# A change to a kernel

A Trainium2 kernel in Tile for eight cores. Each change is traced through the code before it is run; then its result is given, and at the end why.

## The inputs

From the reference program:

~~~python
D_MODEL = 1024
BATCH = 1
SEQ = 1024
DEPTH = 2
GRID_W = 64
CTX_LEN = 256
N_MIXERS = 2
N_HEADS = 16
N_KV_HEADS = 4
HEAD_DIM = D_MODEL // N_HEADS
GQA_GROUP = N_HEADS // N_KV_HEADS
Q_DIM = N_HEADS * HEAD_DIM
KV_DIM = N_KV_HEADS * HEAD_DIM
ROPE_AXIS_DIM = HEAD_DIM // 2
ROPE_THETA = 10000.0
ATTN_SCALE = HEAD_DIM ** -0.5
Q_BLOCK = 128
FOURIER_GROUPS = 4
N_GROUPS = 4
EXPERTS_PER_GROUP = 8
N_EXPERTS = N_GROUPS * EXPERTS_PER_GROUP
TOP_K_IN_GROUP = 2
D_EXPERT = D_MODEL // 2
MOE_BLOCK = 128
N_ATTN_LAYERS = (DEPTH + N_MIXERS - 1) // N_MIXERS
N_FOURIER_LAYERS = DEPTH // N_MIXERS
EPS = 1e-6
kernel_name = 'hybrid_attn_fourier_hmoe_dit'
_drawn_inputs = setup_float32
def setup_float32(seed: int = 0) -> dict:
    key = jax.random.key(0)
    ks = jax.random.split(key, 21)
    nrm = lambda k, shape, s: jax.random.normal(k, shape, jnp.float32) * s
    return {
        'x': nrm(ks[0], (BATCH, SEQ, D_MODEL), 1.0),
        'c': nrm(ks[1], (BATCH, D_MODEL), 1.0),
        'ctx': nrm(ks[2], (BATCH, CTX_LEN, D_MODEL), 1.0),
        'c_ctx': nrm(ks[3], (D_MODEL,), 1.0),
        'w_mod': nrm(ks[4], (DEPTH, D_MODEL, 6 * D_MODEL), 0.5 * D_MODEL ** -0.5),
        'b_mod': nrm(ks[5], (DEPTH, 6 * D_MODEL), 0.02),
        'norm_mix': 1.0 + nrm(ks[6], (DEPTH, D_MODEL), 0.02),
        'norm_ffn': 1.0 + nrm(ks[7], (DEPTH, D_MODEL), 0.02),
        'attn_w_qkv': nrm(ks[8], (N_ATTN_LAYERS, D_MODEL, Q_DIM + 2 * KV_DIM), D_MODEL ** -0.5),
        'attn_q_norm': 1.0 + nrm(ks[9], (N_ATTN_LAYERS, HEAD_DIM), 0.02),
        'attn_k_norm': 1.0 + nrm(ks[10], (N_ATTN_LAYERS, HEAD_DIM), 0.02),
        'attn_w_o': nrm(ks[11], (N_ATTN_LAYERS, Q_DIM, D_MODEL), Q_DIM ** -0.5),
        'fourier_w_o': nrm(ks[12], (N_FOURIER_LAYERS, D_MODEL, D_MODEL), D_MODEL ** -0.5),
        'moe_w_rg': nrm(ks[13], (DEPTH, D_MODEL, N_GROUPS), D_MODEL ** -0.5),
        'moe_b_rg': nrm(ks[14], (DEPTH, N_GROUPS), 0.01),
        'moe_w_re': nrm(ks[15], (DEPTH, D_MODEL, N_EXPERTS), D_MODEL ** -0.5),
        'moe_b_re': nrm(ks[16], (DEPTH, N_EXPERTS), 0.01),
        'moe_w1': nrm(ks[17], (DEPTH, N_EXPERTS, D_MODEL, D_EXPERT), D_MODEL ** -0.5),
        'moe_w3': nrm(ks[18], (DEPTH, N_EXPERTS, D_MODEL, D_EXPERT), D_MODEL ** -0.5),
        'moe_w2': nrm(ks[19], (DEPTH, N_EXPERTS, D_EXPERT, D_MODEL), D_EXPERT ** -0.5),
        'final_norm': 1.0 + nrm(ks[20], (D_MODEL,), 0.02),
    }
def setup_float32(seed=0):
    import zlib
    import numpy as np
    out = dict(_drawn_inputs(seed))
    spreads = {}
    factors = {'ctx': 5.332,
     'norm_mix': 7.958,
     'norm_ffn': 3.563,
     'attn_q_norm': 8.0,
     'attn_k_norm': 8.0,
     'moe_b_rg': 6.341,
     'moe_b_re': 6.064,
     'final_norm': 2.953}
    for name, (base, spread) in spreads.items():
        noise = np.random.default_rng([zlib.crc32(name.encode()), seed]).standard_normal(out[name].shape)
        drawn = base * np.exp(spread * noise) if base else spread * noise
        out[name] = __import__('jax').numpy.asarray(drawn.astype(out[name].dtype))
    for name, factor in factors.items():
        out[name] = (out[name] * factor).astype(out[name].dtype)
    return out
def setup_inputs():
    return {k: jnp.asarray(v).astype(jnp.bfloat16) for k, v in setup_float32(0).items()}
~~~

## The kernel

This version passes the check below. Parts that the changes do not touch are left out, as marked.

~~~python
import contextlib
import math
import numpy as np
import concourse.bass as bass
from concourse import mybir
BF = mybir.dt.bfloat16
F16 = mybir.dt.float16
F32 = mybir.dt.float32
I32 = mybir.dt.int32
ALU = mybir.AluOpType
ACT = mybir.ActivationFunctionType
AX = mybir.AxisListType
# ... lines 13 to 30 left out
def _dft_tables():
    n = np.arange(1024)
    a = 2 * np.pi * (np.outer(n, n) % 1024) / 1024
    cs = np.stack([np.cos(a).reshape(1024, 8, 128), -np.sin(a).reshape(1024, 8, 128)], 2) / 32.0
    d = np.arange(256)
    b = 2 * np.pi * (np.outer(d, d) % 256) / 256
    cd = np.stack([np.cos(b), np.sin(b)], 1) / 16.0
    return cs.reshape(1024, 8, 256).astype(np.float16), cd.astype(np.float16)
def kernel(tc, ins, outs):
# ... lines 40 to 56 left out
    small = tc.sbuf_pool(name="small", bufs=4)
    dram = tc.tile_pool(name="dram", bufs=1, space=bass.MemoryType.DRAM)
# ... lines 59 to 65 stand in the diff
        def wtile(name, pool=None):
            return (pool or wpool).tile([128, 4096], BF, name=name, tag="w")
        chain = [None]
        def dep(i, j, sync):
            tc.add_manual_dep(i.ins, j.ins.name, mybir.DependencyInfo(
                mybir.DependencyClass.Sync if sync else mybir.DependencyClass.NoSync,
                mybir.DependencyReason.DATA), reason="order")
        def ld(dst, src, gate=None):
            i = nc.sync.dma_start(out=dst, in_=src)
            if chain[0] is not None:
                dep(i, chain[0], False)
            if gate is not None:
                dep(i, gate, True)
            chain[0] = i
            return i
        def load_wmod(l, gate=None):
            a = wtile("wmA%d" % l)
            b = wtile("wmB%d" % l)
            v = ins["w_mod"][l].rearrange("(k p) n -> p k n", p=128)
            av = a[:].rearrange("p (k n) -> p k n", k=8)
            bv = b[:, 0:2048].rearrange("p (k n) -> p k n", k=8)
            ld(av, v[:, :, 0:512], gate)
            ld(bv, v[:, :, 512:768])
            return av, bv
        def load_kn(src, c0, name, gate=None):
            t = wtile(name)
            v = t[:].rearrange("p (k n) -> p k n", k=8)
            ld(v, src.rearrange("(k p) n -> p k n", p=128)[:, :, c0:c0 + 512], gate)
# ... lines 94 to 101 left out
        ld(cr[8:16, :], ins["c_ctx"][:].rearrange("(k p) -> k p", p=128))
        identf = const.tile([128, 128], F32, name="identf")
# ... lines 104 to 116 stand in the diff
        gqk = const.tile([128, 2, 64], BF, name="gqk")
        ld(gqk[:, 0, :], ins["attn_q_norm"][0, :].partition_broadcast(128))
        ld(gqk[:, 1, :], ins["attn_k_norm"][0, :].partition_broadcast(128))
        wm1 = [None, None]
        def load_wm1(part):
            t = wtile("wm%d1" % part)
            c0, n = (0, 512) if part == 0 else (512, 256)
# ... lines 124 to 130 stand in the diff
            ld(dc[:], dc_d[bass.ds(pid_sp, 1), :].rearrange("a b -> (a b)").partition_broadcast(128))
            for l in range(2):
# ... lines 133 to 141 left out
        ident = const.tile([128, 128], F16, name="ident")
        nc.vector.tensor_copy(ident[:], identf[:])
# ... lines 144 to 147 left out
        ones16 = const.tile([128, 128], F16, name="ones16")
        nc.vector.memset(ones16[:], 1.0)
# ... lines 150 to 163 left out
        zero16 = const.tile([128, 512], F16, name="zero16")
        nc.gpsimd.memset(zero16[:], 0.0)
# ... lines 166 to 175 left out
        nc.scalar.activation(ex[:], ex[:], ACT.Exp)
# ... lines 177 to 183 left out
        schl = const.tile([128, 2, 2, 8], F16, name="schl")
        gcb = const.tile([128, 44], F32, name="gcb")
        gcol = gcb[:, 0:32].rearrange("p (a l k) -> p a l k", a=2, l=2)
        def columns(psum):
            ps = psum.tile([128, 2, 16], F16, name="ps_sc", tag="mod", bufs=1)
            for i in range(2):
                nc.tensor.transpose(ps[:, i, :], srow[:, i, :], ident[0:16, 0:16])
            nc.vector.tensor_copy(schl[:].rearrange("p a c k -> p (a c k)"), ps[:].rearrange("p a c -> p (a c)"))
            ps = psum.tile([128, 44], BF, name="ps_gc", tag="mod", bufs=1)
            nc.tensor.transpose(ps[:], gr[:], identb[0:44, 0:44])
            nc.vector.tensor_copy(gcb[:], ps[:])
        def ada(l, wm, psum):
            ps = psum.tile([128, 6, 2, 2], F32, name="ps_mod", tag="mod", bufs=1)
            for m in range(6):
# ... lines 198 to 204 stand in the diff
                                    gcb[:, 32 + 6 * l:38 + 6 * l].unsqueeze(2).to_broadcast([128, 6, 2]), op=ALU.add)
            nc.vector.tensor_tensor(res[:], res[:], ps[:, :, 1, :], op=ALU.add)
            with tc.collective(replica_groups=GROUPS, shared_outs=[modT[l][:]], sems=1) as cc:
                (recv,) = cc.sems
# ... lines 209 to 214 stand in the diff
            t = const.tile([128, 8], F32, name=name)
            i = nc.vector.scalar_tensor_tensor(t[:], mcol(l, row, 1 + 3 * kind), 1.0, gcol[:, kind, l, :],
                                               op0=ALU.add, op1=ALU.mult)
            return (t, i) if both else t
        def mod_rows(l, psum):
            ps = psum.tile([128, 128], F32, name="ps_row", tag="mod", bufs=1)
# ... lines 221 to 233 left out
        def rstd_small(ss, P, n, name):
            r = sm([128, n], F32, name + "_r")
            nc.gpsimd.tensor_scalar(ss, ss, EPS, None, op0=ALU.add)
            nc.gpsimd.tensor_tensor(r[:P], ss, neghalf[:P, 0:n], op=ALU.pow)
            return r
        def rstd_of(src, P, name):
            junk = f16t("junk")
            ss = sm([128, 1], F32, name + "_ss")
            nc.scalar.activation(junk[:P], src, ACT.Square, scale=1.0 / 32, accum_out=ss[:P])
            return rstd_small(ss[:P], P, 1, name)
        def rstd_halves(src, name):
            ss = sm([128, 2], F32, name + "_ss")
            for b in range(2):
                junk = tmp.tile([128, 512], F16, name="junkh", tag="junkh", bufs=1)
                nc.scalar.activation(junk[:], src[:, b * 512:(b + 1) * 512], ACT.Square, scale=1.0 / 32,
# ... lines 249 to 254 left out
        def warm(psum, n, after):
            ps = psum.tile([128, 512], F32, name="ps_warm", tag="warm", bufs=1)
            for i in range(n):
                m = nc.tensor.matmul(ps[:], ones16[:], zero16[:, 0:512], start=True, stop=True, skip_group_check=True)
                if i == 0:
                    dep(m, after, True)
        def transpose8(psum, src, P, dst, on_act, tag="tr", bufs=2):
            ps = psum.tile([128, 8, 128], F16, name="ps_tr", tag=tag, bufs=bufs)
            for k in range(8):
                nc.tensor.transpose(ps[:, k, 0:P], src[:P, k * 128:(k + 1) * 128], ident[:P, :P])
            if on_act:
                nc.scalar.copy(dst, ps[:, :, 0:P])
            else:
                nc.vector.tensor_copy(dst, ps[:, :, 0:P])
        def prep_moe(l, psum):
# ... lines 270 to 272 left out
            wf = small.tile([128, 8, 36], F32, name="wf32", bufs=1)
            nc.vector.tensor_tensor(wf[:], wr[:], a[:].unsqueeze(2).to_broadcast([128, 8, 36]), op=ALU.mult)
            whl = const.tile([128, 8, 2, 36], F16, name="whl%d" % l)
            nc.vector.tensor_copy(whl[:, :, 0, :], wf[:])
            nc.vector.tensor_tensor(whl[:, :, 1, :], wf[:], whl[:, :, 0, :], op=ALU.subtract)
# ... lines 278 to 280 left out
            ps = psum.tile([1, 36], F32, name="ps_rb", tag="mod", bufs=1)
# ... lines 282 to 291 left out
        attn = tc.sbuf_pool(name="attn", bufs=1)
        with attn as attn:
            with tc.sbuf_pool(name="start", bufs=1) as st, tc.psum_pool(name="psA", bufs=1) as psA:
                rx = rstd_of(xt[:], 128, "rx")
# ... lines 296 to 301 stand in the diff
                dg = st.tile([128, 160], F32, name="dg")
                nc.vector.memset(dg[:], 0.0)
                nc.vector.tensor_scalar(dg[:, 0:128], identf[:], rx[:], None, op0=ALU.mult)
                nc.vector.tensor_scalar(dg[0:32, 128:160], identf[0:32, 0:32], rc[0:32], None, op0=ALU.mult)
# ... lines 306 to 316 stand in the diff
                        kk = b * 4 + k
                        nc.tensor.transpose(pst[:, k, 0:128], xt[:, kk * 128:(kk + 1) * 128], identb[:])
# ... lines 319 to 324 stand in the diff
                    Sg = const.tile([128, 64], F32, name="S%d" % i)
# ... lines 326 to 331 left out
                    tabs.append((C, Sg))
# ... lines 333 to 338 stand in the diff
                bx = mcol(0, 0, 0)
                bc = mcol(0, 1, 0)
                hT = st.tile([128, 8, 160], F16, name="hT")
                lT = st.tile([128, 8, 160], F16, name="lT")
                for (c0, c1, a, b) in ((0, 128, ax, bx), (128, 160, ac, bc)):
                    for k in range(8):
                        if c0 and k % 2:
                            nc.gpsimd.tensor_scalar(XT[:, k, c0:c1], XT[:, k, c0:c1], a[:, k:k + 1], b[:, k:k + 1],
                                                    op0=ALU.mult, op1=ALU.add)
                        elif k % 4 < 2 or c0:
                            nc.vector.tensor_scalar(XT[:, k, c0:c1], XT[:, k, c0:c1], a[:, k:k + 1], b[:, k:k + 1],
                                                    op0=ALU.mult, op1=ALU.add)
                        else:
                            nc.scalar.activation(XT[:, k, c0:c1], XT[:, k, c0:c1], ACT.Identity,
                                                 bias=b[:, k:k + 1], scale=a[:, k:k + 1])
                    for half in range(2):
# ... lines 355 to 360 stand in the diff
                vcs = st.tile([32, 4, 130], F16, name="vcs")
                nc.gpsimd.memset(vs[:], 1.0)
                nc.gpsimd.memset(vcs[:], 1.0)
                def rope_steps(sv3, dst, P, H, C, Sg, name, pool):
                    dv3 = dst[:P].rearrange("p (h d) -> p h d", h=H)
                    t2 = pool.tile([128, H * 64], F32, name="t2" + name, tag="t2", bufs=1)
                    nc.vector.tensor_tensor(dv3, sv3, C[:P].unsqueeze(1).to_broadcast([P, H, 64]), op=ALU.mult)
                    yield
                    for a in range(2):
                        for hf in range(2):
                            o0 = a * 32 + hf * 16
                            i0 = a * 32 + (1 - hf) * 16
                            nc.vector.tensor_tensor(
                                t2[:P].rearrange("p (h d) -> p h d", h=H)[:, :, o0:o0 + 16],
                                sv3[:, :, i0:i0 + 16],
                                Sg[:P, o0:o0 + 16].unsqueeze(1).to_broadcast([P, H, 16]), op=ALU.mult)
                    yield
                    nc.vector.tensor_tensor(dst[:P], dst[:P], t2[:P], op=ALU.add)
                def rope_apply(*args):
                    for _ in rope_steps(*args, st):
                        pass
                def kv(P, off, vdst, kdst, ropek):
                    ps = psA.tile([128, 512], F32, name="ps_kv", tag="kv", bufs=2)
                    for i, t in enumerate((hT, lT)):
                        for k in range(8):
# ... lines 386 to 397 stand in the diff
                    else:
                        nc.vector.tensor_tensor(kn3, kp.rearrange("p (h d) -> p h d", h=4),
# ... lines 400 to 406 stand in the diff
                    nc.vector.tensor_copy(kd[:P, :, 0, :], k3v)
                    nc.vector.tensor_tensor(kd[:P, :, 1, :], k3v, kd[:P, :, 0, :], op=ALU.subtract)
                    pst = psA.tile([128, 8, 128], F16, name="ps_tr", tag="tr", bufs=2)
                    for h in range(4):
                        nc.tensor.transpose(pst[:, h, 0:P], kd[:P, h].rearrange("p a d -> p (a d)"), ident[:P, :P])
                    nc.vector.tensor_copy(kdst[:], pst[:, 0:4, 0:P])
                    nc.vector.tensor_tensor(vdst[:P, :, 66:130], vp, vdst[:P, :, 0:64], op=ALU.subtract)
                kv(128, 0, vs, ks, True)
                kv(32, 128, vcs, kcs, False)
                with tc.collective(replica_groups=GROUPS, shared_outs=[kall[:], kctx[:], vall[:], vcd[:]], sems=2) as cc:
                    rk, rv = cc.sems
                    cc.remote_dma_broadcast_einops(vall[:], vs[:].rearrange("p h f -> p (h f)"),
                                                   remote_sem=rv, repeat="R p f -> S p R f")
                    cc.remote_dma_broadcast_einops(kall[:].rearrange("p r h t -> p r (h t)"),
                                                   ks[:].rearrange("p h t -> p (h t)"),
                                                   remote_sem=rk, repeat="R p f -> S p R f")
                    cc.remote_dma_broadcast_einops(kctx[:].rearrange("p r h t -> p r (h t)"),
                                                   kcs[:].rearrange("p h t -> p (h t)"),
                                                   remote_sem=rk, repeat="R p f -> S p R f")
                    cc.remote_dma_broadcast_einops(vcd[:], vcs[:].rearrange("p h f -> p (h f)"),
# ... lines 427 to 432 stand in the diff
                qsc = const.tile([128, 16], F32, name="qsc")
                nqsc = const.tile([128, 16], F32, name="nqsc")
                qsrc = []
                for b, wq in enumerate((wq0, wq1)):
                    psq = psA.tile([128, 512], F32, name="ps_q", tag="q", bufs=2)
# ... lines 438 to 442 left out
                def q_half(b, src, pool, psum, tag, bufs):
                    h8 = slice(b * 8, b * 8 + 8)
                    qsq = pool.tile([128, 512], F32, name="qsq", tag="t2", bufs=1)
                    nc.scalar.activation(qsq[:], src, ACT.Square, scale=0.125)
                    qss = sm([128, 8], F32, "qss")
                    nc.vector.tensor_reduce(qss[:], qsq[:].rearrange("p (h d) -> p h d", h=8), AX.X, ALU.add)
                    nc.vector.tensor_scalar(qss[:], qss[:], EPS, None, op0=ALU.add)
                    nc.gpsimd.tensor_tensor(qsc[:, h8], qss[:], neghalf[:, 0:8], op=ALU.pow)
                    yield
                    q32 = pool.tile([128, 512], F32, name="q32", tag="q32", bufs=1)
                    for _ in rope_steps(src.rearrange("p (h d) -> p h d", h=8), q32, 128, 8, tabs[0][0], tabs[0][1],
                                        "q", pool):
                        yield
                    qd = pool.tile([128, 2, 8, 2, 64], F16, name="qd", tag="qd", bufs=1)
                    q3 = q32[:].rearrange("p (h d) -> p h d", h=8)
                    nc.scalar.copy(qd[:, 0], q3.unsqueeze(2).to_broadcast([128, 8, 2, 64]))
                    yield
                    nc.vector.tensor_tensor(qd[:, 1, :, 0, :], q3, qd[:, 0, :, 0, :], op=ALU.subtract)
                    qdc = nc.vector.tensor_copy(qd[:, 1, :, 1, :], qd[:, 1, :, 0, :])
# ... lines 462 to 468 stand in the diff
                            nc.scalar.copy(qT[:, h8, hl, :], pst[:])
                        yield
                    qm = nc.vector.tensor_scalar(qsc[:, h8], qsc[:, h8], 0.125, None, op0=ALU.mult)
                    dep(qm, qdc, False)
                    nc.vector.tensor_scalar(nqsc[:, h8], qsc[:, h8], -1.0, None, op0=ALU.mult)
                q1s = f32t("q1s")[:, 0:512]
                gen = q_half(0, qsrc[0][:], st, psA, "tr", 2)
                next(gen)
                nc.scalar.copy(q1s, qsrc[1][:])
                for _ in gen:
                    pass
                ada(1, wm1, psA)
                wo = [load_kn(ins["attn_w_o"][0], 0, "wo0", gate=vld)]
                wo.append(load_kn(ins["attn_w_o"][0], 512, "wo1"))
# ... lines 483 to 485 left out
                for l in range(2):
                    ld(sendb[l][:].rearrange("a b -> (a b)").rearrange("(p r f) -> p r f", p=128, r=8),
                       zero16[:].unsqueeze(1).to_broadcast([128, 8, 512]))
            MOEW = ("moe_w1", "moe_w3", "moe_w2")
            ew0 = [[load_expert_part(0, g, nm) for nm in MOEW] for g in range(3)]
# ... lines 491 to 518 stand in the diff
                        if half:
                            nc.scalar.copy(PT[:, 5:10, :], pst[:, 0:5, :])
                        else:
                            nc.vector.tensor_copy(PT[:, 0:5, :], pst[:, 0:5, :])
# ... lines 523 to 536 stand in the diff
                        nc.vector.tensor_tensor(on[:, h - 3:h + 1, :], po[:, :, 0:64],
                                                rec[:].unsqueeze(2).to_broadcast([128, 4, 64]), op=ALU.mult)
            x1 = keep.tile([128, 1024], F32, name="x1", tag="xr", bufs=2)
            with tc.psum_pool(reuse_waits="tile", name="psC", bufs=1) as psC:
                mp1 = prep_moe(1, psC)
                mod_rows(1, psC)
                o_hi = f16t("o_hi")
                o_lo = f16t("o_lo")
                oT = f16t("oT")
                olT = f16t("olT")
                oTv = oT[:].rearrange("p (k t) -> p k t", k=8)
                olTv = olT[:].rearrange("p (k t) -> p k t", k=8)
                for q in range(4):
                    s = slice(q * 256, q * 256 + 256)
                    nc.scalar.copy(o_hi[:, s], ont[:, s])
                    nc.vector.tensor_tensor(o_lo[:, s], ont[:, s], o_hi[:, s], op=ALU.subtract)
                transpose8(psC, o_hi, 128, oTv, False)
                transpose8(psC, o_lo, 128, olTv, True)
                for b in range(2):
# ... lines 556 to 566 stand in the diff
            hi = f16t("hi_m")
            lo = f16t("lo_m")
            for b in range(2):
                s = slice(b * 512, b * 512 + 512)
                nc.scalar.activation(hi[:, s], xin[:, s], ACT.Copy, scale=r[:])
                nc.vector.scalar_tensor_tensor(lo[:, s], xin[:, s], r[:], hi[:, s], op0=ALU.mult, op1=ALU.subtract)
            with tc.sbuf_pool(reuse_waits="tile", name="moe%d" % l, bufs=1) as mp:
# ... lines 574 to 580 left out
                with tc.collective(replica_groups=GROUPS, shared_outs=[hd[l][:], rr[:]], sems=2) as cc, \
                        tc.psum_pool(reuse_waits="tile", name="psR%d" % l, bufs=1) as psR:
                    cc.remote_dma_broadcast_einops(hd[l][:], hi[:], remote_sem=cc.sems[0], repeat="R p f -> S (R p) f")
                    hTt = f16t("hT_m")
                    lTt = f16t("lT_m")
                    hT = hTt[:].rearrange("p (k t) -> p k t", k=8)
# ... lines 587 to 599 stand in the diff
                        for k in range(8):
                            nc.tensor.matmul(pl[:], t[:, k, :], whl[:, k].rearrange("p a n -> p (a n)"),
# ... lines 602 to 606 left out
                    nc.vector.reduce_max(gm[:], lg[:, 0:4], axis=AX.X)
# ... lines 608 to 610 left out
                    nc.scalar.activation(d4[:], d4[:], ACT.Exp, accum_out=pg[:])
# ... lines 612 to 617 left out
                    nc.vector.tensor_reduce(ls[:], le[:].rearrange("p g j -> p j g"), AX.X, ALU.add)
# ... lines 619 to 623 left out
                    nc.scalar.activation(e2[:], d2[:], ACT.Exp)
# ... lines 625 to 641 left out
                    cc.remote_dma_broadcast_einops(rr[:].rearrange("p r a g -> p r (a g)"),
                                                   rt[:].rearrange("p r a g -> p r (a g)"),
                                                   remote_sem=cc.sems[1], rearrange="R p S f -> S p R f")
# ... lines 645 to 649 left out
                    nc.vector.tensor_reduce(mh[:, 32:40], rr[:, :, 0, :], AX.X, ALU.max)
# ... lines 651 to 659 left out
                                                op=ALU.add)
                    pp = psR.tile([128, 40], F32, name="pp", tag="pp", bufs=1)
# ... lines 662 to 667 stand in the diff
                    tv = sm([128, 8, 4, 4], F16, "tv")
                    nc.vector.tensor_copy(tv[:, :, :, 0], tid[:].unsqueeze(2).to_broadcast([128, 8, 4]))
                    nc.vector.tensor_tensor(tv[:, :, :, 1],
                                            pp[:, 32:40].unsqueeze(2).to_broadcast([128, 8, 4]),
                                            r64[:].unsqueeze(2).to_broadcast([128, 8, 4]), op=ALU.add)
                    nc.vector.tensor_copy(tv[:, :, :, 2], rr[:, :, 1, :])
                    nc.vector.tensor_tensor(tv[:, :, :, 3], rr[:, :, 1, :], tv[:, :, :, 2], op=ALU.subtract)
                    ppo = sm([128, 8], F32, "ppo")
                    nc.vector.tensor_copy(ppo[:], pp[:, 32:40])
                    pi = psR.tile([128, 4, 4], F32, name="pi", tag="pi", bufs=1)
                    for g in range(4):
# ... lines 679 to 686 stand in the diff
                        nc.vector.tensor_copy(gl[:], pi[:, g, 3:4])
                        nc.vector.tensor_tensor(gate[:, g:g + 1], pi[:, g, 2:3], gl[:], op=ALU.add)
                        xg = mp.tile([128, 1024], F16, name="xg%d" % g)
                        gd = nc.gpsimd.indirect_dma_start(xg[:], None, hd[l][:],
                                                     bass.IndirectOffsetOnAxis(ap=idx[:, g, 0:1], axis=0))
# ... lines 692 to 696 left out
                def bookkeeping(psE):
                    fv = mp.tile([128, 2], F32, name="fv")
                    nc.vector.tensor_reduce(fv[:, 0:1], pm[:].rearrange("p r g -> p (r g)"), AX.X, ALU.max)
                    rk = mp.tile([128, 8], F32, name="rk")
                    nc.vector.scalar_tensor_tensor(rk[:], ppo[:], 1.0, mh[:, 32:40], op0=ALU.add, op1=ALU.mult)
                    nc.vector.tensor_reduce(fv[:, 1:2], rk[:], AX.X, ALU.max)
# ... lines 703 to 706 left out
                    nc.tensor.matmul(pfl[:], ff[:], ones16[:, 0:1], start=True, stop=True)
                    fl = mp.tile([1, 1], F32, name="fl")
                    nc.vector.tensor_copy(fl[:], pfl[:])
                    with tc.collective(replica_groups=GROUPS, shared_outs=[flr[:]], sems=1) as cf:
                        cf.remote_dma_broadcast_einops(flr[:], fl[:], remote_sem=cf.sems[0], repeat="R p f -> S p (R f)")
                        cf.wait_inc(cf.sems[0], 16, acquire=[flr[:]])
                    fm = mp.tile([1, 1], F32, name="fm")
                    nc.vector.tensor_reduce(fm[:], flr[:], AX.X, ALU.max)
# ... lines 715 to 727 left out
                    nc.vector.tensor_reduce(ofs[:], of[:], AX.X, ALU.add)
                    nc.vector.tensor_scalar(ofs[:], ofs[:], 511.0, None, op0=ALU.min)
                    nc.vector.tensor_copy(oi[:], ofs[:])
                with tc.psum_pool(reuse_waits="tile", name="psE%d" % l, bufs=1) as psE:
                    for g in range(4):
                        w1, w3, w2 = ew[g]
                        xT = mp.tile([128, 8, 128], F16, name="xT", tag="xT", bufs=2)
                        for b in range(2):
                            pst = psE.tile([128, 4, 128], F16, name="ps_tr", tag="tr", bufs=2)
                            for k in range(4):
                                nc.tensor.transpose(pst[:, k, :], xgs[g][:, (b * 4 + k) * 128:(b * 4 + k + 1) * 128], ident[:])
                            for k in range(4):
                                kk = b * 4 + k
                                if b:
                                    nc.scalar.activation(xT[:, kk, :], pst[:, k, :], ACT.Identity,
                                                         bias=shc[:, kk:kk + 1], scale=acl[:, kk:kk + 1])
                                else:
                                    nc.vector.tensor_scalar(xT[:, kk, :], pst[:, k, :], acl[:, kk:kk + 1],
                                                            shc[:, kk:kk + 1], op0=ALU.mult, op1=ALU.add)
# ... lines 747 to 765 left out
                            py = psE.tile([128, 512], F32, name="py", tag="py", bufs=2)
# ... lines 767 to 775 left out
                with tc.If(rv > 0):
                    with tc.psum_pool(name="psX%d" % l, bufs=1) as psX, tc.sbuf_pool(name="fb%d" % l, bufs=1) as fb:
# ... lines 778 to 787 left out
                        with tc.For_i(0, 32) as e:
# ... lines 789 to 795 left out
                            for m in range(4):
# ... lines 797 to 812 left out
                                for b in range(2):
                                    nc.tensor.matmul(py[:, b * 512:(b + 1) * 512], hm[:], wb[:, b * 512:(b + 1) * 512],
                                                     start=(m == 0), stop=(m == 3), skip_group_check=True)
                            for b in range(2):
                                s = slice(b * 512, b * 512 + 512)
# ... lines 818 to 820 left out
                with tc.collective(replica_groups=GROUPS, shared_outs=[recvb[l][:]], sems=1) as cc:
                    (recv,) = cc.sems
                    cc.remote_dma_broadcast_einops(recvb[l][:], sendb[l][:], remote_sem=recv,
                                                   rearrange="R (S p) f -> S (R p) f")
                    cc.wait_inc(recv, 16, acquire=[recvb[l][:]])
                ys = []
                for i in range(2):
                    yy = f16t("yy%d" % i)
                    gd = nc.gpsimd.indirect_dma_start(yy[:], None, recvb[l][:],
                                                      bass.IndirectOffsetOnAxis(ap=oi[:, i:i + 1], axis=0))
                    ys.append(yy)
                after(4, gd)
                t = f32t("ysum")
                nc.vector.scalar_tensor_tensor(t[:], ys[0][:], fs[:], xin[:], op0=ALU.mult, op1=ALU.add)
                for b in range(2):
                    s = slice(b * 512, b * 512 + 512)
                    nc.vector.scalar_tensor_tensor(xout[:, s], ys[1][:, s], fs[:], t[:, s], op0=ALU.mult, op1=ALU.add)
        with tc.sbuf_pool(reuse_waits="tile", name="w2pool", bufs=1) as w2pool:
# ... lines 839 to 841 left out
            wf = []
            ew1 = []
            rows = {}
            todo = [(g, nm) for g in range(3) for nm in MOEW]
            def more(n, gate=None):
                for _ in range(n):
# ... lines 848 to 851 left out
            def after0(g, gate):
                if g == 0:
                    wf.append(load_kn(ins["fourier_w_o"][0], 0, "wf0"))
                    wf.append(load_kn(ins["fourier_w_o"][0], 512, "wf1"))
                elif g == 1:
                    rows["g11"] = row_load(1, 2, "g11")
# ... lines 858 to 871 left out
            with tc.sbuf_pool(reuse_waits="tile", name="four", bufs=1) as fp, tc.psum_pool(reuse_waits="tile", name="psF", bufs=1) as psF:
                a1 = acol(1, 0, 0, "a1")
                b1s = const.tile([128, 8], F32, name="b1s")
                nc.vector.tensor_scalar(b1s[:], mcol(1, 0, 0), dc[:], None, op0=ALU.mult)
# ... lines 876 to 882 stand in the diff
                    cc.remote_dma_broadcast_einops(H[:], hi[:], remote_sem=recv, repeat="R p f -> S p R f")
# ... lines 884 to 886 left out
                for d in range(8):
                    pg = psF.tile([128, 256], F32, name="pg", tag="pg", bufs=2)
                    for k in range(8):
                        nc.tensor.matmul(pg[:], H[:, k, d * 128:(d + 1) * 128], dft[:, k, :], start=(k == 0), stop=(k == 7))
                    if d % 2:
                        nc.scalar.activation(GT[:, d, :], pg[:], ACT.Copy, scale=a1[:, d:d + 1])
# ... lines 893 to 897 left out
                FTt = f16t("FT")
                FT = FTt[:].rearrange("p (k t) -> p k t", k=8)
                for g in range(4):
                    pf = psF.tile([128, 2, 128], F32, name="pf", tag="pf", bufs=2)
                    for m in range(2):
                        n = 0
                        for kd in range(2):
                            for c in range(2):
                                nc.tensor.matmul(pf[:, m, :], cd[:, kd, c, m * 128:(m + 1) * 128],
                                                 GT[:, 2 * g + kd, c * 128:(c + 1) * 128], start=(n == 0), stop=(n == 3),
                                                 skip_group_check=True)
                                n += 1
                    if g % 2:
                        nc.scalar.copy(FT[:, 2 * g:2 * g + 2, :], pf[:])
                    else:
                        nc.vector.tensor_copy(FT[:, 2 * g:2 * g + 2, :], pf[:])
# ... lines 914 to 923 stand in the diff
            ld(gfin[:], ins["final_norm"][:].partition_broadcast(128))
# ... lines 925 to 927 left out
            with tc.sbuf_pool(reuse_waits="tile", name="fin", bufs=1) as fin:
# ... lines 929 to 932 left out
                for b in range(2):
                    s = slice(b * 512, b * 512 + 512)
                    nc.vector.scalar_tensor_tensor(ob[:, s], x4[:, s], r[:], gfin[:, s], op0=ALU.mult, op1=ALU.mult)
                with tc.collective(replica_groups=GROUPS, shared_outs=[allo[0][:], allo[1][:]], sems=2) as cc:
                    for b in range(2):
                        s = slice(b * 512, b * 512 + 512)
                        cc.remote_dma_broadcast_einops(allo[b][:], ob[:, s], remote_sem=cc.sems[b],
                                                       repeat="R p f -> S p R f")
                    for b in range(2):
                        cc.wait_inc(cc.sems[b], 16, acquire=[allo[b][:]])
                for b in range(2):
                    s = slice(b * 512, b * 512 + 512)
                    (nc.scalar if b else nc.sync).dma_start(out=ov[:, :, s], in_=allo[b][:])
~~~

## The check

Each version is built for the chip and then run in the instruction-level simulator with its race detector on. The run must end, and the outputs must be finite and agree with the reference within bounds. A version can fail by a data race, a semaphore race, a deadlock, NaN or inf, wrong values, a read of memory that it has not written, or a refusal by the build. The simulator fills memory that was never written with NaN and refuses most reads of bytes that still belong to an earlier tile. Tile gives a tile its slot at its first write; tiles of one tag take their slots in the order in which the code first writes them, while other ready work may be reordered; a deadlock over slots is found when the kernel is built.

## Change 1, to the kernel above

~~~diff
--- before.py
+++ after.py
@@ -59,7 +59,7 @@
     with const as const, wpool as wpool, keep as keep, tmp as tmp, small as small, dram as dram:
         def f32t(name, bufs=2):
             return tmp.tile([128, 1024], F32, name=name, tag="f32", bufs=bufs)
-        def f16t(name, bufs=6):
+        def f16t(name, bufs=5):
             return tmp.tile([128, 1024], F16, name=name, tag="f16", bufs=bufs)
         def sm(shape, dt, name):
             return small.tile(shape, dt, name=name, tag="s_" + name, bufs=2)
@@ -104,13 +104,13 @@
         ld(identf[:], ident_d[:, :])
         xt = keep.tile([128, 1024], BF, name="xt")
         ld(xt[:], ins["x"][0, :, :])
-        wm0 = load_wmod(0)
         ct = keep.tile([32, 1024], BF, name="ct")
         ld(ct[:], ins["ctx"][0, :, :])
         gr = const.tile([44, 128], BF, name="gr")
         ld(gr[32:44, :], ins["b_mod"][:, :].rearrange("l (m p) -> (l m) p", p=128))
         ld(gr[0:16, :], ins["norm_mix"][:, :].rearrange("l (k p) -> (l k) p", p=128))
         ld(gr[16:32, :], ins["norm_ffn"][:, :].rearrange("l (k p) -> (l k) p", p=128))
+        wm0 = load_wmod(0)
         wkv = load_kn(ins["attn_w_qkv"][0], 1024, "wkv")
         rope = const.tile([128, 2, 64], F32, name="rope")
         ld(rope[:], rope_d[bass.ds(pid_sp * 128, 128), :])
@@ -124,7 +124,6 @@
             v = t[:, 0:8 * n].rearrange("p (k n) -> p k n", k=8)
             ld(v, ins["w_mod"][1].rearrange("(k p) n -> p k n", p=128)[:, :, c0:c0 + n])
             wm1[part] = v
-        load_wm1(0)
         wrs = []
         def small_loads():
             ld(tri[:], tri_d[:, :])
@@ -198,7 +197,7 @@
                 w, c0 = (wm[0], m * 128) if m < 4 else (wm[1], (m - 4) * 128)
                 o = ps[:, m, :, :].rearrange("p a c -> p (a c)")
                 for k in range(8):
-                    nc.tensor.matmul(o, w[:, k, c0:c0 + 128], schl[:, :, :, k].rearrange("p a c -> p (a c)"),
+                    last = nc.tensor.matmul(o, w[:, k, c0:c0 + 128], schl[:, :, :, k].rearrange("p a c -> p (a c)"),
                                      start=(k == 0), stop=(k == 7), skip_group_check=True)
             res = small.tile([128, 6, 2], F32, name="modres", bufs=1)
             nc.vector.tensor_tensor(res[:], ps[:, :, 0, :],
@@ -209,6 +208,7 @@
                 cc.remote_dma_broadcast_einops(modT[l][:], res[:].rearrange("p m c -> p (m c)"), remote_sem=recv,
                                                repeat="R p f -> S p R f")
                 cc.wait_inc(recv, 16, acquire=[modT[l][:]])
+            return last
         def mcol(l, row, i):
             return modT[l][:].rearrange("p r (m c) -> p (r m) c", c=2)[:, 8 * i:8 * i + 8, row]
         def acol(l, kind, row, name, both=False):
@@ -296,6 +296,7 @@
                 rc = rstd_of(ct[:], 32, "rc")
                 qT = attn.tile([128, 16, 2, 128], F16, name="qT")
                 kall = attn.tile([128, 8, 4, 128], F16, name="kall")
+                kb = attn.tile([128, 5, 4, 128], F16, name="kb")
                 kctx = attn.tile([128, 8, 4, 32], F16, name="kctx")
                 vall = attn.tile([128, 8, 520], F16, name="vall")
                 vctx = attn.tile([128, 2, 520], F16, name="vctx")
@@ -306,11 +307,9 @@
                 rB = psA.tile([128, 160], F32, name="rB", tag="kv", bufs=2)
                 nc.tensor.matmul(rB[:], onesf[:], dg[:], start=True, stop=True)
                 rBs = st.tile([128, 160], F32, name="rBs")
+                rbi = nc.vector.tensor_copy(rBs[:], rB[:])
                 columns(psA)
-                ada(0, wm0, psA)
-                rbi = nc.vector.tensor_copy(rBs[:], rB[:])
-                warm(psA, 12, rbi)
-                XT = st.tile([128, 8, 160], F32, name="XT")
+                XT = st.tile([128, 8, 160], F32, name="XT", tag="XT", bufs=1)
                 for b in range(2):
                     pst = psA.tile([128, 4, 160], BF, name="ps_xt", tag="tr", bufs=2)
                     for k in range(4):
@@ -319,6 +318,8 @@
                         nc.tensor.transpose(pst[:, k, 128:160], ct[:, kk * 128:(kk + 1) * 128], identb[0:32, 0:32])
                     nc.vector.tensor_tensor(XT[:, b * 4:b * 4 + 4, :], pst[:],
                                             rBs[:].unsqueeze(1).to_broadcast([128, 4, 160]), op=ALU.mult)
+                gm0 = ada(0, wm0, psA)
+                warm(psA, 10, gm0)
                 tabs = []
                 for i in range(2):
                     C = const.tile([128, 64], F32, name="C%d" % i)
@@ -333,6 +334,7 @@
                 ax, axi = acol(0, 0, 0, "ax", True)
                 wq0 = load_kn(ins["attn_w_qkv"][0], 0, "wq0", gate=axi)
                 wq1 = load_kn(ins["attn_w_qkv"][0], 512, "wq1")
+                load_wm1(0)
                 load_wm1(1)
                 small_loads()
                 ac = acol(0, 0, 1, "ac")
@@ -355,6 +357,7 @@
                         s = slice(half * 4, half * 4 + 4)
                         nc.scalar.copy(hT[:, s, c0:c1], XT[:, s, c0:c1])
                         nc.vector.tensor_tensor(lT[:, s, c0:c1], XT[:, s, c0:c1], hT[:, s, c0:c1], op=ALU.subtract)
+                kbuf = st.tile([128, 8, 160], F32, name="kbuf", tag="XT", bufs=1)[:].rearrange("p a b -> p (a b)")
                 ks = st.tile([128, 4, 128], F16, name="ks")
                 kcs = st.tile([128, 4, 32], F16, name="kcs")
                 vs = st.tile([128, 4, 130], F16, name="vs")
@@ -386,12 +389,11 @@
                             nc.tensor.matmul(ps[:P], t[:, k, off:off + P], wkv[:, k, :],
                                              start=(i == 0 and k == 0), stop=(i == 1 and k == 7))
                     kp = ps[:P, 0:256]
-                    sq = st.tile([128, 256], F32, name="ksq", tag="k32", bufs=4)
+                    sq, kn, k32 = (kbuf[:, i * 256:(i + 1) * 256] for i in ((0, 1, 2) if ropek else (3, 4, 0)))
                     nc.scalar.activation(sq[:P], kp, ACT.Square, scale=0.125)
                     ss = sm([128, 4], F32, "kss")
                     nc.vector.tensor_reduce(ss[:P], sq[:P].rearrange("p (h d) -> p h d", h=4), AX.X, ALU.add)
                     r = rstd_small(ss[:P], P, 4, "kr")
-                    kn = st.tile([128, 256], F32, name="kn", tag="k32", bufs=4)
                     kn3 = kn[:P].rearrange("p (h d) -> p h d", h=4)
                     if ropek:
                         rope_apply(kp.rearrange("p (h d) -> p h d", h=4), kn, P, 4, tabs[1][0], tabs[1][1], "k")
@@ -400,7 +402,6 @@
                                                 gqk[:P, 1, :].unsqueeze(1).to_broadcast([P, 4, 64]), op=ALU.mult)
                     vp = ps[:P, 256:512].rearrange("p (h d) -> p h d", h=4)
                     nc.scalar.copy(vdst[:P, :, 0:64], vp)
-                    k32 = st.tile([128, 256], F32, name="kk", tag="k32", bufs=4)
                     k3v = k32[:P].rearrange("p (h d) -> p h d", h=4)
                     nc.vector.tensor_tensor(k3v, kn3, r[:P].unsqueeze(2).to_broadcast([P, 4, 64]), op=ALU.mult)
                     kd = st.tile([128, 4, 2, 64], F16, name="kd", tag="kd", bufs=1)
@@ -427,6 +428,7 @@
                                                    remote_sem=rv, repeat="R p f -> S (R p) f")
                     cc.wait_inc(rk, 32, acquire=[kall[:], kctx[:]])
                     cc.wait_inc(rv, 32, acquire=[vall[:], vcd[:]])
+                nc.scalar.dma_start(out=kb[64:128], in_=kall[0:64, 3:8])
                 vld = nc.scalar.dma_start(out=vctx[:], in_=vcd[:].rearrange("(a p) f -> p a f", p=128))
                 mp0 = prep_moe(0, psA)
                 mod_rows(0, psA)
@@ -462,7 +464,9 @@
                     for hl in range(2):
                         pst = psum.tile([128, 8, 128], F16, name="ps_tr", tag=tag, bufs=bufs)
                         for k in range(8):
-                            nc.tensor.transpose(pst[:, k, :], qd[:, hl, k].rearrange("p a d -> p (a d)"), ident[:])
+                            tq = nc.tensor.transpose(pst[:, k, :], qd[:, hl, k].rearrange("p a d -> p (a d)"), ident[:])
+                        if b == 0 and hl == 0:
+                            warm(psum, 3, tq)
                         if hl:
                             nc.vector.tensor_copy(qT[:, h8, hl, :], pst[:])
                         else:
@@ -491,28 +495,45 @@
             ont = f32t("on")
             on = ont[:].rearrange("p (h d) -> p h d", h=16)
             with tc.sbuf_pool(reuse_waits="tile", name="pp", bufs=1) as ppool, tc.psum_pool(reuse_waits="tile", name="psB", bufs=1) as psB:
-                gen = q_half(1, q1s, ppool, psB, "pt", 1)
+                gen = q_half(1, q1s, ppool, psB, "pt", 2)
+                SS = psB.tile([128, 2560], F32, name="SS")
+                lo_mm = lo_nb = None
                 for h in range(16):
                     kvh = h // 4
-                    S = psB.tile([128, 1536], F32, name="S", tag="S", bufs=2)
-                    for ch in range(3):
-                        for hl in range(2):
-                            if ch < 2:
-                                rhs = kall[:, ch * 4:(ch + 1) * 4, kvh, :]
-                                o = S[:, ch * 512:(ch + 1) * 512]
-                            else:
-                                rhs = kctx[:, :, kvh, :]
-                                o = S[:, 1024:1280]
-                            nc.tensor.matmul(o, qT[:, h, hl, :], rhs, start=(hl == 0), stop=(hl == 1))
+                    par = h % 2
+                    S = SS[:, par * 1280:(par + 1) * 1280]
+                    c0, x0 = (256, 0) if par else (0, 1024)
+                    for (o0, n, rhs) in ((c0, 512, kall[:, 0:4, kvh, :]), (c0 + 512, 512, kall[:, 4:8, kvh, :]),
+                                         (x0, 256, kctx[:, :, kvh, :])):
+                        mm = nc.tensor.matmul(S[:, o0:o0 + n], qT[:, h, 0, :], rhs, start=True, stop=False,
+                                              skip_group_check=True)
+                        if lo_mm is not None:
+                            dep(mm, lo_mm, False)
+                    for (o0, n, rows, rhs) in (
+                            (c0, 384, slice(0, 64), kall[0:64, 0:3, kvh, :]),
+                            (c0 + 512, 512, slice(64, 128), kb[64:128, 1:5, kvh, :]),
+                            (x0, 256, slice(0, 64), kctx[0:64, :, kvh, :]),
+                            (c0 + 384, 128, slice(64, 128), kb[64:128, 0, kvh, :])):
+                        mm = nc.tensor.matmul(S[:, o0:o0 + n], qT[rows, h, 1, :], rhs, start=False, stop=True,
+                                              skip_group_check=True)
+                    lo_mm = mm
+                    if h == 1:
+                        wps = psB.tile([128, 512], F32, name="wps", tag="pt", bufs=2)
+                        for i in range(8):
+                            wm_ = nc.tensor.matmul(wps[:], ones16[:], zero16[:, 0:512], start=True, stop=True,
+                                                   skip_group_check=True)
+                            dep(wm_, lo_mm, False)
                     m = sm([128, 1], F32, "m")
-                    nc.vector.reduce_max(m[:], S[:, 0:1280], axis=AX.X)
+                    rm = nc.vector.reduce_max(m[:], S, axis=AX.X)
+                    if h == 1:
+                        dep(rm, lo_nb, False)
                     nb = sm([128, 1], F32, "nb")
-                    nc.vector.tensor_tensor(nb[:], m[:], nqsc[:, h:h + 1], op=ALU.mult)
+                    lo_nb = nc.vector.tensor_tensor(nb[:], m[:], nqsc[:, h:h + 1], op=ALU.mult)
                     P = ppool.tile([128, 1280], F16, name="P", tag="P", bufs=2)
-                    nc.scalar.activation(P[:], S[:, 0:1280], ACT.Exp, bias=nb[:], scale=qsc[:, h:h + 1])
+                    nc.scalar.activation(P[:], S, ACT.Exp, bias=nb[:], scale=qsc[:, h:h + 1])
                     PT = ppool.tile([128, 10, 128], F16, name="PT", tag="PT", bufs=2)
                     for half in range(2):
-                        pst = psB.tile([128, 8, 128], F16, name="ps_pt", tag="pt", bufs=1)
+                        pst = psB.tile([128, 8, 128], F16, name="ps_pt", tag="pt", bufs=2)
                         for k in range(5):
                             kk = half * 5 + k
                             nc.tensor.transpose(pst[:, k, :], P[:, kk * 128:(kk + 1) * 128], ident[:])
@@ -523,14 +544,14 @@
                     if h % 4 == 0:
                         po = psB.tile([128, 4, 66], F32, name="po", tag="po", bufs=1)
                     for k in range(10):
-                        vsrc = vall[:, k, :] if k < 8 else vctx[:, k - 8, :]
+                        kk = (k - 2) % 10 if par else k
+                        vsrc = vall[:, kk, :] if kk < 8 else vctx[:, kk - 8, :]
                         vb = kvh * 130
                         nc.tensor.matmul(po[:, h % 4, 0:65], PT[:, k, :], vsrc[:, vb:vb + 65],
                                          start=(k == 0), stop=False, skip_group_check=True)
                         nc.tensor.matmul(po[:, h % 4, 0:64], PT[:, k, :], vsrc[:, vb + 66:vb + 130],
                                          start=False, stop=(k == 9), skip_group_check=True)
-                    for _ in range(2):
-                        next(gen, None)
+                    next(gen, None)
                     if h % 4 == 3:
                         rec = sm([128, 4], F32, "rec")
                         nc.vector.reciprocal(rec[:], po[:, :, 64])
@@ -556,11 +577,12 @@
                     y = psC.tile([128, 512], F32, name="ps_y", tag="y", bufs=2)
                     for i, t in enumerate((oTv, olTv)):
                         for k in range(8):
-                            nc.tensor.matmul(y[:], t[:, k, :], wo[b][:, k, :],
+                            ym = nc.tensor.matmul(y[:], t[:, k, :], wo[b][:, k, :],
                                              start=(i == 0 and k == 0), stop=(i == 1 and k == 7))
                     s = slice(b * 512, b * 512 + 512)
                     nc.vector.tensor_tensor(x1[:, s], y[:], g10[:, s], op=ALU.mult)
                     nc.vector.tensor_tensor(x1[:, s], x1[:, s], xt[:, s], op=ALU.add)
+                warm(psC, 18, ym)
         def moe(l, xin, xout, ew, prep, g2, late, after):
             whl, bhl, acl, shc = prep
             r = rstd_halves(xin, "rm")
@@ -587,13 +609,20 @@
                     lT = lTt[:].rearrange("p (k t) -> p k t", k=8)
                     for b in range(2):
                         for (src, dst) in ((hi, hT), (lo, lT)):
-                            pst = psR.tile([128, 4, 128], F16, name="ps_tr", tag="tr", bufs=4)
+                            pst = psR.tile([128, 4, 128], F16, name="ps_tr", tag="tr", bufs=3)
                             for k in range(4):
                                 nc.tensor.transpose(pst[:, k, :], src[:, (b * 4 + k) * 128:(b * 4 + k + 1) * 128], ident[:])
                             if src is hi:
                                 nc.vector.tensor_copy(dst[:, b * 4:b * 4 + 4, :], pst[:])
                             else:
                                 nc.scalar.copy(dst[:, b * 4:b * 4 + 4, :], pst[:])
+                    wps = psR.tile([128, 512], F32, name="wps", tag="wps", bufs=1)
+                    def fill(n, after=None):
+                        for i in range(n):
+                            w = nc.tensor.matmul(wps[:], ones16[:], zero16[:, 0:512], start=True, stop=True,
+                                                 skip_group_check=True)
+                            if after is not None:
+                                dep(w, after, False)
                     pl = psR.tile([128, 72], F32, name="pl", tag="pl", bufs=1)
                     nc.tensor.matmul(pl[:], ones16[0:1, :], bhl[:].rearrange("p a n -> p (a n)"), start=True, stop=False)
                     for i, t in enumerate((hT, lT)):
@@ -662,6 +691,7 @@
                     nc.tensor.matmul(pp[:], tri[:], mh[:], start=True, stop=False)
                     nc.tensor.matmul(pp[:], ones16[:], zs[3][:, 8:18, :].rearrange("p a g -> p (a g)"),
                                      start=False, stop=True)
+                    fill(2)
                     pm = sm([128, 8, 4], F32, "pm")
                     nc.vector.scalar_tensor_tensor(pm[:], pp[:, 0:32].rearrange("p (r g) -> p r g", r=8), 1.0,
                                                    rr[:, :, 0, :], op0=ALU.add, op1=ALU.mult)
@@ -679,8 +709,9 @@
                         for R in range(8):
                             oh = mp.tile([128, 128], F16, name="oh", tag="oh", bufs=8)
                             nc.vector.tensor_scalar(oh[:], iota1[:], pm[:, R, g:g + 1], None, op0=ALU.is_equal)
-                            nc.tensor.matmul(pi[:, g, :], oh[:], tv[:, R, g, :], start=(R == 0), stop=(R == 7),
-                                             skip_group_check=True)
+                            pim = nc.tensor.matmul(pi[:, g, :], oh[:], tv[:, R, g, :], start=(R == 0), stop=(R == 7),
+                                                   skip_group_check=True)
+                        fill(4, pim)
                         nc.vector.tensor_copy(idx[:, g, 0:1], pi[:, g, 0:1])
                         nc.vector.tensor_scalar(idx[:, g, 1:2], pi[:, g, 1:2], 1024.0, None, op0=ALU.add)
                         gl = sm([128, 1], F32, "gl")
@@ -876,7 +907,7 @@
                 r = rstd_halves(x2, "rf")
                 hi = f16t("hi_f")
                 hfi = nc.scalar.activation(hi[:], x2[:], ACT.Copy, scale=r[:])
-                warm(psF, 14, hfi)
+                warm(psF, 22, hfi)
                 H = fp.tile([128, 8, 1024], F16, name="H")
                 with tc.collective(replica_groups=GROUPS, shared_outs=[H[:]], sems=1) as cc:
                     (recv,) = cc.sems
@@ -914,10 +945,11 @@
                 for b in range(2):
                     y = psF.tile([128, 512], F32, name="ps_yf", tag="y", bufs=2)
                     for k in range(8):
-                        nc.tensor.matmul(y[:], FT[:, k, :], wf[b][:, k, :], start=(k == 0), stop=(k == 7))
+                        ym = nc.tensor.matmul(y[:], FT[:, k, :], wf[b][:, k, :], start=(k == 0), stop=(k == 7))
                     s = slice(b * 512, b * 512 + 512)
                     nc.vector.tensor_tensor(x3[:, s], y[:], rows["g11"][:, s], op=ALU.mult)
                     nc.vector.tensor_tensor(x3[:, s], x3[:, s], x2[:, s], op=ALU.add)
+                warm(psF, 18, ym)
             x4 = keep.tile([128, 1024], F32, name="x4", tag="xr", bufs=2)
             g21 = row_load(1, 5, "g21")
             gfin = tmp.tile([128, 1024], BF, name="gfin", tag="gn", bufs=1)
~~~

### Trace

1. The diff in order, contents only.
   - `f16t` drops from 6 to 5 slots.
   - `load_wmod(0)` moves after the `gr` loads. `load_wm1(0)` moves after `wq1`.
   - `ada` names its matmul `last` and returns it.
   - New tile `kb` [128,5,4,128] F16 in `attn`, 5120 bytes per partition.
   - The `rBs` copy moves before `columns`. `XT` gets tag "XT", bufs 1. `ada(0)` moves after the XT transposes, followed by a warm of 10.
   - `kbuf` shares tag "XT" and replaces the four "k32" slots.
   - A scalar-queue DMA copies `kall[0:64, 3:8]` to `kb[64:128]`.
   - `q_half` gets a warm of 3 after its first transposes.
   - The attention scores move to one tile `SS` [128,2560] F32, with "pt" at 2 slots, half-height low matmuls, a rotated V order for odd heads, and one `next(gen)` per head.
   - Warms are added in psC and psF, and `fill` with `wps` in psR, where "tr" goes from 4 to 3.

2. Can five f16 slots close a cycle? In psC the live set is `o_hi`, `o_lo`, `oT`, `olT`: four. In moe it is `hi`, `lo`, `hTt`, `lTt`, and later `yy0` and `yy1`. `hi` is last read by the broadcast and the transposes, both before the `yy` writes. In the Fourier part it is `hi_f` and `FT`. No printed tile waits for one five places younger. Other users may sit in left-out lines.

3. Weight order. The tag "w" sequence is now wmA0, wmB0, wkv, wq0, wq1, wm01, wm11, wo0. `wq0` is gated on `axi`, which needs `modT[0]`, written by `ada(0)` from wmA0/wmB0. Those loads stand ahead of the gate in the sync chain. `wm1[0]` is filled before `ada(1, wm1, psA)`. The late `load_wm1(0)` waits behind the gate but feeds nothing ahead of it.

4. Start block. `rbi` now reads `rB` directly after its matmul; `rBs` is written before the XT products. `gm0` is the last matmul of `ada(0)`; `dep(m, gm0, True)` points backwards, so it can be met. psA tags: mod 1, kv 2, tr 2, warm 1, q 2 = 8 banks, and the warm in `q_half` reuses tag "warm".

5. `kbuf`: 8·160 = 1280 floats = five slices of 256. The first call takes 0, 1, 2 and the second 3, 4, 0. Slice 0 was `sq` of the first call, reduced before `k32` of the second is written; the overlap is within one tile, so it is tracked. The slot frees once `hT` and `lT` are made, and every XT reader precedes the `kbuf` line. `kn` is now an access pattern, but `dst[:P].rearrange` and `kn[:P]` still apply. `sq` is written by the Square before the reduce, and `kn` by rope or by the multiply.

6. Space. `st` loses 4096, f16 loses 2048, `attn` gains 5120: less in total at the start phase. In the attention phase the growth is 3072, but `ppool` (t2 2048, q32 2048, qd 4096, P 5120, PT 5120 = 18432) replaces an `st` of roughly 24 KB. It does not form a new peak there.

7. `kb`. Who writes it before the low matmuls? The scalar DMA, placed after `cc.wait_inc(rk, 32, acquire=[kall[:], kctx[:]])`. It fills only partitions 64–127, and the only reads are `kb[64:128, ...]`. It is an SBUF-to-SBUF copy with partitions in dim 0 on both sides, hence legal.

8. Is the low arithmetic right? `qd[:, 1]` holds q_lo in both halves, so `qT[0:64, h, 1]` and `qT[64:128, h, 1]` are equal. `kd` puts k_hi in 0–63 and k_lo in 64–127. Before, the term was q_lo·(k_hi+k_lo); now it is q_lo·k_hi. The dropped product of two fp16 remainders is about 2^-22 relative. Columns: c0..+383 use ranks 0–2; c0+384 uses `kb` index 0 = rank 3; c0+512 uses indices 1–4 = ranks 4–7; x0 uses the context. All 1280 columns are covered once.

9. Banks of `SS`: 10240 bytes = 5 banks. Even head: c0=0 gives banks 0 and 1; x0=1024 gives the first half of bank 2. Odd head, base 1280: x0=0 gives 1280–1535, the second half of bank 2; c0=256 gives 1536–2047 (bank 3) and 2048–2559 (bank 4). No matmul crosses a bank. SS 5 + pt 2 + po 1 = 8.

10. Bank 2 is shared: does head 1's `start=True` clear head 0's open group? The PSUM page of the Trainium skill says it clears the bits of the whole bank, not the data. It would matter only between head 0's high and low x matmuls. `dep(mm, lo_mm, False)` puts every high matmul of h+1 behind the final low matmul of h, and the x low precedes it in the code, with same-bank order against the next x high. Matmuls start and complete in order, so head 0's sum is complete and its data survive.

11. Collision in bank 2: head 0's Exp reads it while head 1 writes the other half. Both are in one tile, so same-bank accesses of different engines are serialised; likewise reduce_max(1) against Exp(0). The price is time. `dep(rm, lo_nb)` at h=1 points back to head 0, so there is no cycle.

12. Row tiles. The PSUM page warns that two row tiles writing one bank × quadrant at once collide. Rows 0–63 write c0 (384 columns, bank A), rows 64–127 write c0+512 (bank B), rows 0–63 write bank 2, rows 64–127 write c0+384 (bank A). Can the first and fourth overlap? The fourth uses the row group of the second and follows its 512 columns; the first has only 384 and started earlier, so it has ended. Neighbours in flight use A/B, then 2/A (or B/2 in passing): distinct. Were `kb` late at h=0, the second and fourth would both be delayed, in that order. Safe as issued, though only by order; no semaphore guards it. This is the thinnest place.

13. "pt" slots: head 0 takes two `ps_pt`, then `wps` at h=1, then head 1's. `wps` waits for `lo_mm` of head 1, which waits for Exp(0) through bank 2. The earlier `ps_pt` tiles need only Exp(0) and their copies. No cycle.

14. V order. Odd head: k=0→8, k=1→9, k=2→0, k=9→7. P columns 0–255 are context and the rest ranks 0–7, so it matches. Even heads are unchanged.

15. Generator pace. Yields: 1 after `qss`, 2 from rope, 1 after `qd`, 2 for hl: 6. The seventh `next`, at the end of h=6, runs the scale by 0.125 and `nqsc`. Head 8 is the first to need them; one head is spare. `rows` as a loop name is rebound by `rows = {}` before its later uses.

16. Fills. psR gives up one "tr" bank for `wps`, total unchanged. psC shows mod 1, tr 2, y 2, warm 1 = 6; psF shows pg 2, pf 2, y 2, warm 1 = 7. `fill(4, pim)` writes only its own bank, and `pi` is not in it. `ym` is set before each warm.

17. Weighing: no printed line yields a certain fault. The riskiest new access is the c0+384 write from rows 64–127 into a bank also written from rows 0–63. It is closed by the tuple order that puts the 512-column matmul between them. Next is bank 2, closed by `dep(mm, lo_mm, False)`. The forecast is that the version passes, with residual risk in that row-tile pair and in left-out f16 users.

Verdict before the run: it passes the check (chance of passing: 82 in 100).

### Result

The version failed with a data race.

~~~text
concourse.bass_interp.WorkerRaceCondition: Worker process crashed during simulation: 2 (exit code 1), 4 (exit code 1)
Worker 2 raised bass_rust.PsumBankConflict: PSUM bank conflict (core 1): PE WRITE(SS_686) and the earlier PE WRITE(SS_686) both use PSUM bank 0, partitions 0-31, and nothing orders them: the earlier instruction is PE instruction #474 and engine PE is only synchronized with PE instructions through #466. PSUM collision: two Tensor Engine matmuls from different row tiles (stationary operands at SBUF partitions 0 and 64, tiling mode 64x128) write the same PSUM bank quadrant (partitions 0-127 and 0-127) without ordering. The PE array runs different row tiles of one tiling mode concurrently; on trn2 [cut]
Prior Instruction I-690 :  PE Matmult out=[dt.float32@SS_686_set:[[2560, 128], [1, 384]]] in=[dt.float16@kall_206_set:[[4096, 64], [512, 3], [1, 128]], dt.float16@qT_205_set+128:[[4096, 64], [1, 128]]] start_tensor_calc=False stop_tensor_calc=True tile_size=(64, 128) tile_position=(0, 0) ldweights=False  layer=timed_kernel
Current Instruction I-693 :  PE Matmult out=[dt.float32@SS_686_set+384:[[2560, 128], [1, 128]]] in=[dt.float16@kb_207_set+163840:[[2560, 64], [1, 128]], dt.float16@qT_205_set+262272:[[4096, 64], [1, 128]]] start_tensor_calc=False stop_tensor_calc=True tile_size=(64, 128) tile_position=(64, 0) ldweights=False  update:S[PE_88]+=7 layer=timed_kernel
Prior Instruction Traceback:
File "kernel.py", line 517, in kernel
mm = nc.tensor.matmul(S[:, o0:o0 + n], qT[rows, h, 1, :], rhs, start=False, stop=True,
Current Instruction Traceback:
File "kernel.py", line 517, in kernel
mm = nc.tensor.m
~~~

## Trying a fix

The message names two TensorE writes of `SS` in PSUM bank 0 for head 0. I-690 writes columns 0 to 383 from `kall[0:64, 0:3]`, row tile 0; I-693 writes columns 384 to 511 from `kb[64:128, 0]`, row tile 64. TensorE is synchronised only through #466, and the earlier write is #474. The message is cut in its trn2 remark. The change's fourth low tuple, `(c0 + 384, 128, slice(64, 128), ...)`, sets this off. Steps 12 and 17 named the pair, but the 512-column matmul between them is no synchronisation: row tiles run concurrently. Odd heads repeat it in bank 3. Each bank needs one row tile for its low products, or a wait or an explicit drain between the two. Taking rank 3 from `kall[0:64]` gives one row tile per bank without a wait, and leaves ranks 4 to 7 on rows 64 to 127.

~~~diff
--- before.py
+++ after.py
@@ -297,5 +297,5 @@
                 qT = attn.tile([128, 16, 2, 128], F16, name="qT")
                 kall = attn.tile([128, 8, 4, 128], F16, name="kall")
-                kb = attn.tile([128, 5, 4, 128], F16, name="kb")
+                kb = attn.tile([128, 4, 4, 128], F16, name="kb")
                 kctx = attn.tile([128, 8, 4, 32], F16, name="kctx")
                 vall = attn.tile([128, 8, 520], F16, name="vall")
@@ -429,5 +429,5 @@
                     cc.wait_inc(rk, 32, acquire=[kall[:], kctx[:]])
                     cc.wait_inc(rv, 32, acquire=[vall[:], vcd[:]])
-                nc.scalar.dma_start(out=kb[64:128], in_=kall[0:64, 3:8])
+                nc.scalar.dma_start(out=kb[64:128], in_=kall[0:64, 4:8])
                 vld = nc.scalar.dma_start(out=vctx[:], in_=vcd[:].rearrange("(a p) f -> p a f", p=128))
                 mp0 = prep_moe(0, psA)
@@ -511,8 +511,7 @@
                             dep(mm, lo_mm, False)
                     for (o0, n, rows, rhs) in (
-                            (c0, 384, slice(0, 64), kall[0:64, 0:3, kvh, :]),
-                            (c0 + 512, 512, slice(64, 128), kb[64:128, 1:5, kvh, :]),
-                            (x0, 256, slice(0, 64), kctx[0:64, :, kvh, :]),
-                            (c0 + 384, 128, slice(64, 128), kb[64:128, 0, kvh, :])):
+                            (c0, 512, slice(0, 64), kall[0:64, 0:4, kvh, :]),
+                            (c0 + 512, 512, slice(64, 128), kb[64:128, :, kvh, :]),
+                            (x0, 256, slice(0, 64), kctx[0:64, :, kvh, :])):
                         mm = nc.tensor.matmul(S[:, o0:o0 + n], qT[rows, h, 1, :], rhs, start=False, stop=True,
                                               skip_group_check=True)
~~~

Banks 0, 2 and 3 now receive low products only from rows 0 to 63, banks 1 and 4 only from rows 64 to 127, so no bank meets two row tiles of one tiling mode. The widths 512, 512 and 256 cover all 1280 columns. `lo_mm` becomes the context product, which still precedes the next head's start in bank 2. `kb` shrinks by 1024 bytes per partition. The remaining risk is a later fault that the race hid, such as slots, `f16t` or bank 2. Chance of passing: 81 in 100.

The patched version passed the check.

The run confirms that one row tile per bank for the low products clears the race and the outputs stay within bounds; the patched version was not run on a chip. The patch cures the fault, with no added order. It gives up the even split over row groups: rows 0–63 now take 768 columns a head and rows 64–127 take 512, against 640 each. The same tuples serve odd heads, so no other printed place needs mending.

## Why change 1 failed

The deciding rule is on the PSUM page of the Trainium skill: different row tiles may not access one bank at the same time, disjoint columns included, and software must order them. Before the change every score matmul used all 128 rows, so no bank of `S` met two row tiles.

Chip harm is unclear. The page measures a collision error for such writes when they overlap; a 512-column matmul on the later one's own rows lies between, so overlap looks unlikely, but that is an inference.

The trace in hindsight. Step 12 is the wrong one. It closed the pair with "the first has only 384 and started earlier, so it has ended", while conceding "no semaphore guards it": a duration estimate was taken as an order. The printed tuples give all that was needed: `c0` with `slice(0, 64)`, `c0 + 384` with `slice(64, 128)`, one 512-column bank, and no `dep` or wait between them. `dep(mm, lo_mm, False)` concerns the next head's high matmuls and is NoSync, so it adds queue order alone; `dep(wm_, lo_mm, False)` and `dep(rm, lo_nb, False)` are NoSync as well and do not stand between the two writes. Step 17 then called the tuple order a closing line, though its ranking of this access as the riskiest was right. Step 9's five banks for `SS` and eight in psB, step 1's 5120 bytes for `kb` and step 15's six yields hold on a recount.

To carry over. When a change splits matmuls over row groups, list for each PSUM bank and 32-partition quadrant the rows of the stationary operand of every matmul that writes there; two different row tiles of one tiling mode that share a bank and quadrant need a synchronised order, and queue order, disjoint columns or an estimate of duration does not supply it.
